# A change to a kernel

A Trainium2 kernel in raw Bass. Each change is traced through the code before it is run; then its result is given, and at the end why.

## The inputs

From the reference program:

~~~python
D_MODEL = 1024
BATCH = 1
SEQ = 1024
DEPTH = 1
DEC_BATCH = 8
DEC_SEQ = 8
PAST_LEN = 1024
PAGE_SIZE = 128
HEAD_DIM = 64
N_ATT_HEADS = 8
ATT_WIDTH = N_ATT_HEADS * HEAD_DIM
N_ML_HEADS = 8
ML_WIDTH = N_ML_HEADS * HEAD_DIM
DIL_GROUPS = ((128, 1), (512, 4), (2048, 16))
W_MAX = max(w for w, _ in DIL_GROUPS)
ML_CHUNK = 64
CONV_W = 4
N_MEM = 256
N_X_HEADS = 4
X_HEAD_DIM = D_MODEL // N_X_HEADS
D_FF = -(-8 * D_MODEL // (3 * 256)) * 256
RMS_EPS = 1e-6
NEG_INIT = -1e30
PROJ_SPLITS = (ATT_WIDTH, ATT_WIDTH, ATT_WIDTH, 2 * ML_WIDTH, ML_WIDTH, ML_WIDTH, N_ML_HEADS, N_ML_HEADS)
N_IN = sum(PROJ_SPLITS)
kernel_name = 'hybrid_dilated_attn_mlstm_decoder_step'
~~~

The reference program's inputs, by name, type and shape:

~~~text
x_prompt: float32 [1, 1024, 1024]
x_sample: float32 [8, 8, 1024]
mem_prompt: float32 [1, 256, 1024]
cache_win_k: float32 [8, 1024, 8, 64]
cache_win_v: float32 [8, 1024, 8, 64]
cache_mem_k: float32 [8, 256, 4, 256]
cache_mem_v: float32 [8, 256, 4, 256]
state_conv: float32 [8, 3, 1024]
state_mlstm_C: float32 [8, 8, 64, 64]
state_mlstm_n: float32 [8, 8, 64]
state_mlstm_m: float32 [8, 8]
g_mix: float32 [1024]
w_in: float32 [1024, 3600]
conv_w: float32 [4, 1024]
conv_b: float32 [1024]
b_ig: float32 [8]
b_fg: float32 [8]
b_og: float32 [512]
g_attn_out: float32 [512]
g_mlstm_out: float32 [512]
w_out: float32 [1024, 1024]
g_cross: float32 [1024]
g_mem: float32 [1024]
w_cq: float32 [1024, 1024]
w_ck: float32 [1024, 1024]
w_cv: float32 [1024, 1024]
w_co: float32 [1024, 1024]
g_ffn: float32 [1024]
w_gate: float32 [1024, 2816]
w_up: float32 [1024, 2816]
w_down: float32 [2816, 1024]
g_final: float32 [1024]
~~~

## The kernel

This version passes the check below. Parts that the changes do not touch are left out, as marked.

~~~python
from contextlib import ExitStack
import numpy as np
import concourse.bass as bass
from concourse import mybir
F32 = mybir.dt.float32
F32R = mybir.dt.float32r
ALU = mybir.AluOpType
ACT = mybir.ActivationFunctionType
AX_X = mybir.AxisListType.X
P = 128
D = 1024
KB = D // P
SEQ = 1024
DB, DT = 8, 8
NS = DB * DT
N = SEQ + NS
TT = 9
PAST = 1024
H, HD = 8, 64
NP = H // 2
AW = H * HD
NMEM, XH, XD = 256, 4, 256
# ... lines 23 to 27 left out
CHUNKS = ((0, 384), (384, 384), (768, 320))
NC = SEQ // P
G_MIX, G_CROSS, G_MEM, G_FFN, G_FINAL = 0, 8, 16, 24, 32
G_ATT, G_ML, CONV_W, CONV_B, B_OG, N_PAR = 40, 44, 48, 80, 88, 92
# ... lines 32 to 44 left out
    for pair in range(DB // 2):
# ... lines 46 to 68 left out
def build(nc, A, O):
    with ExitStack() as ctx:
        def sem(name):
            return ctx.enter_context(nc.semaphore(name))
        PS = ctx.enter_context(nc.psum_tensor("psum", [P, 8, 512], F32))
        BASE = 16512
        AT = {"ident": 0, "ones": 128, "params_T": 256, "eps": 352, "small": 360, "sample_q_wide": 512,
              "sample_k_new": 2560, "sample_v_new": 2816, "scratch": 3328, "weights": 7680, "x_hi": 13824, "x_lo": 22528,
              "wide": 31232, "end": 52992}
        def sb(name, *shape, at=None, dt=F32):
            at = AT[name] if at is None else at
            return nc.alloc_sbuf_tensor_at(name, list(shape), dt, offset=BASE + 4 * at)
        HB = sb("wide", P, AT["end"] - AT["wide"])
        XT0 = sb("residual_T_first", P, KB * N, at=AT["wide"])
        BIG = KB * N
        XTF = sb("residual_T", P, KB * N, at=AT["wide"] + BIG + 4352)
        XHI, XLO = (sb(n, P, KB * N, dt=F32R) for n in ("x_hi", "x_lo"))
        XN = sb("work_1", P, KB * N, at=AT["x_hi"])
        XW = sb("work_2", P, KB * N, at=AT["x_lo"])
        WRT = sb("weights_work", P, 6144, at=AT["weights"])
        RAW = sb("weights_raw", P, 2 * KB * P, at=AT["weights"])
        WHI = sb("weights_hi", P, 2 * KB * P, at=AT["weights"] + 2 * KB * P, dt=F32R)
        WLO = sb("weights_lo", P, 2 * KB * P, at=AT["weights"] + 4 * KB * P, dt=F32R)
        GHI = sb("hidden_hi", P, 6 * N, at=AT["wide"], dt=F32R)
        GLO = sb("hidden_lo", P, 6 * N, at=AT["wide"] + 6 * N, dt=F32R)
        SC = sb("scratch", P, 4352)
        IDENT = sb("ident", P, P)
        ONES = sb("ones", P, P)
        PAR = sb("params_T", P, N_PAR)
        EPSC = sb("eps", P, 1)
# ... lines 99 to 103 left out
        def cut(t, start, *shape):
            n = int(np.prod(shape))
            v = t[:, start:start + n]
            if len(shape) == 2:
                return v.rearrange("p (a b) -> p a b", b=shape[1])
            if len(shape) == 3:
                return v.rearrange("p (a b c) -> p a b c", b=shape[1], c=shape[2])
            return v
        XT = cut(XTF, 0, KB, N)
        x0 = cut(XT0, 0, KB, N)
        xn = cut(XN, 0, KB, N)
        xhi, xlo = cut(XHI, 0, KB, N), cut(XLO, 0, KB, N)
        cat = cut(HB, 0, KB, N)
        raw = cut(RAW, 0, 2, KB, P)
        whi, wlo = cut(WHI, 0, 2, KB, P), cut(WLO, 0, 2, KB, P)
        ghi, glo = cut(GHI, 0, 6, N), cut(GLO, 0, 6, N)
        nsq = cut(SC, 0, 2, N)
        nacc = cut(SC, 2 * N, N)
        nr = cut(SC, 3 * N, N)
        silu_g = cut(SC, 0, 2, N)
        phase_done = sem("phase_done")
        act_step, dve_step, pool_step = sem("act_step"), sem("dve_step"), sem("pool_step")
        w_landed = [sem(f"w_landed{i}") for i in range(2)]
        w_high, w_split = sem("w_high"), sem("w_split")
        n_high, n_half, n_low = sem("norm_high"), sem("norm_product"), sem("norm_low")
        z_ready, z_taken = sem("z_ready"), sem("z_taken")
        sq_ready, sq_summed, bcast_ready, rnorm_ready, norm_done = (
            sem("sq_ready"), sem("sq_summed"), sem("bcast_ready"), sem("rnorm_ready"),
            sem("norm_done"))
# ... lines 133 to 139 left out
        class Chain:
# ... lines 141 to 146 left out
            def meet(self):
                self.phase += 1
                self.eng.drain().then_inc(phase_done, 1)
# ... lines 150 to 196 stand in the diff
                for w, part in ((whi, 0), (whi, 1), (wlo, 0)):
                    for c, (t0, n) in enumerate(chunks):
# ... lines 199 to 205 stand in the diff
                    pe.wait_ge(z_taken, i * 2 + (n0 - ffn_blocks + s - 1))
                products(s, x, nk, chunks, before).then_inc(z_ready, 1)
# ... lines 208 to 230 stand in the diff
                nc.scalar.activation(nsq[:, (j0 + k) % 2, 0:cols], src[:, k, 0:cols], ACT.Square).then_inc(sq_ready, 1)
            act.wait_ge(bcast_ready, r0 + 1)
            chain = chains["act"]
            for c, (t0, w) in enumerate(CHUNKS):
                w = min(w, cols - t0)
                if w > 0:
                    last = nc.scalar.activation(nr[:, t0:t0 + w], PS[:, c, 0:w], ACT.Ln, bias=EPSC[:, 0:1],
                                                scale=1.0 / (nb * P))
            chain(last)
# ... lines 240 to 246 stand in the diff
                dve.wait_ge(sq_ready, j0 + k + 1)
                if k:
                    dve.wait_ge(sq_summed, j0 + k)
                    nc.vector.tensor_tensor(nacc[:, 0:cols], nacc[:, 0:cols], nsq[:, (j0 + k) % 2, 0:cols],
                                            ALU.add).then_inc(sq_summed, 1)
                else:
                    nc.vector.tensor_copy(nacc[:, 0:cols], nsq[:, (j0 + k) % 2, 0:cols]).then_inc(sq_summed, 1)
            meanwhile()
            dve.wait_ge(rnorm_ready, r0 + 1)
            def scaled(k, out):
                return nc.vector.scalar_tensor_tensor(out=out, in0=src[:, k, 0:cols], scalar=PAR[:, gain + k:gain + k + 1],
                                                      in1=nr[:, 0:cols], op0=ALU.mult, op1=ALU.mult)
            if not isinstance(dst, tuple):
                for k in range(nb):
                    last = scaled(k, dst[:, k, 0:cols])
                last.then_inc(norm_done, 1)
                return
            hi, lo = dst
            dve.wait_ge(sq_summed, j0 + nb)
            for k in range(nb + 1):
                if k < nb:
                    if k >= 2:
                        dve.wait_ge(n_low, s0 + k - 1)
                    scaled(k, nsq[:, k % 2, 0:cols]).then_inc(n_half, 1)
                if k:
                    dve.wait_ge(n_high, s0 + k)
                    nc.vector.tensor_tensor(lo[:, k - 1, 0:cols], nsq[:, (k - 1) % 2, 0:cols], hi[:, k - 1, 0:cols].bitcast(F32),
                                            ALU.subtract).then_inc(n_low, 1)
            dve.wait_ge(n_low, s0 + nb)
# ... lines 276 to 283 stand in the diff
                    mm = nc.tensor.matmul(PS[:, c, 0:w], ONES[:, :], nacc[:, t0:t0 + w], start=True, stop=True)
            mm.then_inc(bcast_ready, 1)
        def normed(pe, r0, s0):
            def before(k):
                if k == 0:
                    pe.wait_ge(rnorm_ready, r0 + 1)
                pe.wait_ge(n_low, s0 + k + 1)
            return before
# ... lines 292 to 334 left out
        aq, ak, av = (cut(HB, BIG + j * NP * N, NP, N) for j in range(3))
        akv = cut(HB, BIG + NP * N, 2 * NP, N)
        vtok = cut(HB, NP * N, TT - 1, AW)
        xt_stored, xt_back = sem("xt_stored"), sem("xt_back")
        AW0 = BIG + 2 * NP * N
# ... lines 340 to 346 stand in the diff
        k_stored = [sem(f"k_stored{i}") for i in range(4)]
        def kv_turn_tensor(pe):
            for g in range(2 * TT):
                t, which = g // 2, g % 2
# ... lines 351 to 356 left out
        def kv_turn_scalar(act):
            act.wait_ge(xt_stored, 16)
            for g in range(2 * TT):
                t, which = g // 2, g % 2
# ... lines 361 to 414 left out
        UNITS = [(h, qb) for h in range(H) for qb in range(NC)]
        GROUPS = [(u, g) for u, (h, qb) in enumerate(UNITS) for g in range((qb + 4) // 4)]
        after = {u: sum(1 for v, _ in GROUPS if v <= u) for u in range(len(UNITS))}
# ... lines 418 to 489 left out
            def take(u):
                h, qb = UNITS[u]
                for g in range((qb + 4) // 4):
                    n = after[u - 1] + g if u else g
                    w = min(4, qb + 1 - 4 * g) * P
                    act.wait_ge(pt_ready, n + 1)
                    if g == 0 and u >= 2:
                        act.wait_ge(o_ready, u - 1)
                    nc.scalar.activation(prob_T[u % 2][:, 512 * g:512 * g + w], PS[:, 4 + n % 2, 0:w], ACT.Copy).then_inc(pt_taken, 1)
# ... lines 499 to 521 left out
        qk = cut(HB, BIG, 2 * NP, N)
        mv = cut(HB, BIG + 2 * NP * N, NP, N)
        sig_o = cat[:, NP:2 * NP, :]
# ... lines 525 to 536 left out
        cols = cut(XN, ML0 + 2824, TT, 4, H)
        colx = cut(XN, ML0 + 3112, TT, 3, H)
        dec = cut(XN, ML0 + 3328, NP, NC + DB)
        bgate = cut(XN, ML0 + 3392, 2)
        mrow = cut(XN, ML0 + 3404, NC + DB)
        dkrow = cut(XN, ML0 + 3420, NC + DB)
# ... lines 543 to 554 stand in the diff
        conv_x = cut(XW, 0, KB, DB, 11)
        state_rows = cut(XW, 704, D)
# ... lines 557 to 565 left out
        def ml_tables(sp):
            sp.wait_ge(phase_done, 4 * PH["ml_proj"])
            with nc.allow_non_contiguous_dma(reason="small tables and columns"):
                for dst, src in ((head_sel.rearrange("p a b -> p (a b)"), A["head_sel"]),
                                 (pair_sel[0:H].rearrange("p a b -> p (a b)"), A["pair_sel"]),
# ... lines 571 to 577 stand in the diff
        gw_zeroed, gw_high, gw_split = sem("gw_zeroed"), sem("gw_high"), sem("gw_split")
        def gates_split(dve):
            dve.wait_ge(gw_landed, 32)
            nc.vector.tensor_copy(whi[:, 0], gate_w).then_inc(gw_high, 1)
            dve.wait_ge(gw_high, 1)
            nc.vector.tensor_tensor(wlo[:, 0], gate_w, whi[:, 0].bitcast(F32), ALU.subtract).then_inc(gw_split, 1)
        def gates_tensor(pe):
            pe.wait_ge(gw_split, 1)
            products(0, (xhi, xlo), KB, CHUNKS).then_inc(gate_ready, 1)
# ... lines 587 to 600 stand in the diff
            for g in range(TT + 5):
# ... lines 602 to 1217 left out
        mem_T = cut(HB, 2048, KB, NMEM)
        mvT = cut(HB, 4096, KB, NMEM)
# ... lines 1220 to 1230 stand in the diff
            for g in range(4):
                t, half = g // 2, g % 2
# ... lines 1233 to 1235 left out
        def mem_turn_vector(dve):
            for g in range(4):
# ... lines 1238 to 1243 stand in the diff
                for j in range(4):
                    mm = nc.tensor.transpose(PS[:, g, j * P:(j + 1) * P], src[:, 4 * half + j, t * P:(t + 1) * P], IDENT[:, :])
                mm.then_inc(mkv_turned, 1)
        def mkv_turn_scalar(act):
            for g in range(8):
                dst, t, half = (mk_tok, mv_tok)[g // 4], g % 4 // 2, g % 2
# ... lines 1250 to 1256 left out
        cq = cat
# ... lines 1258 to 1299 left out
            def high(t):
                act.wait_ge(xo_ready, t + 1)
                nc.scalar.activation(xhi[:, :, t * P:(t + 1) * P], PS[:, 6:8, :].rearrange("p a (j n) -> p (a j) n", j=4), ACT.Copy)\
                    .then_inc(xo_high, 1)
# ... lines 1304 to 1330 left out
            def low(t):
                dve.wait_ge(xo_high, t + 1)
                nc.vector.tensor_tensor(xlo[:, :, t * P:(t + 1) * P], out8, xhi[:, :, t * P:(t + 1) * P].bitcast(F32), ALU.subtract)\
                    .then_inc(xo_taken, 1)
# ... lines 1335 to 1435 left out
        def xsample_scalar(act):
# ... lines 1437 to 1446 left out
            for quad in range(2):
# ... lines 1448 to 1459 left out
                for k in range(KB):
                    out, src = sample_out(quad, k, xhi)
                    last = nc.scalar.activation(out, src, ACT.Copy)
                last.then_inc(yo_high, 1)
        def xsample_vector(dve):
            for quad in range(2):
# ... lines 1466 to 1471 left out
                nc.vector.tensor_scalar(yl[:, :], yl[:, :], xrec[:, 0:1], None, ALU.mult).then_inc(yn_ready, 1)
                dve.wait_ge(yo_high, quad + 1)
                for k in range(KB):
# ... lines 1475 to 1481 stand in the diff
                    pe.wait_ge(w_split, i * 2 + (n0 + s + 1))
                    if first:
# ... lines 1484 to 1534 stand in the diff
        def out_tensor(pe):
# ... lines 1536 to 1551 left out
        def out_store(sp):
# ... lines 1553 to 1558 left out
                    sp.dma_start(O["y_s"].rearrange("b t d -> (b t) d"), yst[0:NS, t % 4, :]).then_inc(y_stored[t % 4], 16)
# ... lines 1560 to 1567 stand in the diff
        count = 0
        for name, blocks in (("aq", 4), ("akv", 8), ("qk", 8), ("mv", 4), ("mo", 4), ("out", 8), ("mk", 8), ("mv2", 8), ("cq", 8),
                             ("co", 8), *((f"{x}{g}", 2 * n if x == "ffn" else KB) for g, n in enumerate(FGROUPS) for x in ("ffn", "down"))):
# ... lines 1571 to 1582 stand in the diff
            load_inputs(sp)
            win = A["w_in"]
# ... lines 1585 to 1605 left out
            sp.wait_ge(phase_done, 4 * PH["win"])
            sp.dma_start(XTF[:, :], XT_DRAM).then_inc(xt_back, 16)
            proj_load(sp, [w_view(A["w_out"])], 8, NB["out"])
# ... lines 1609 to 1616 stand in the diff
                proj_load(sp, [w_view(A[w], q0 * P) for w in ("w_gate", "w_up")], 2 * nb, NB[f"ffn{g}"])
                proj_load(sp, [w_view(A["w_down"], 0, q0 * P, nb)], KB, NB[f"down{g}"], nb)
# ... lines 1619 to 1621 left out
        @block.tensor
        def _(pe):
# ... lines 1624 to 1631 stand in the diff
            c.meet()
# ... lines 1633 to 1638 left out
            proj_tensor(pe, (xhi, xlo), 8, NB["qk"])
            proj_tensor(pe, (xhi, xlo), 4, NB["mv"])
            proj_tensor(pe, (xhi, xlo), 4, NB["mo"])
# ... lines 1642 to 1655 left out
            norm_tensor(pe, 4, N, *J["att"])
            norm_tensor(pe, 4, N, *J["ml"])
            proj_tensor(pe, (xhi, xlo), 8, NB["out"], before_first=normed(pe, J["ml"][1], J["att"][2]))
# ... lines 1659 to 1686 stand in the diff
        @block.scalar
# ... lines 1688 to 1705 stand in the diff
            c.meet()
# ... lines 1707 to 1712 left out
            chunk_scalar(act, [NC])
# ... lines 1714 to 1742 stand in the diff
        @block.vector
# ... lines 1744 to 1753 stand in the diff
            c.meet()
# ... lines 1755 to 1763 stand in the diff
            c.meet()
# ... lines 1765 to 1772 left out
            c.meet()
# ... lines 1774 to 1817 stand in the diff
                elif name == "conv_state":
# ... lines 1819 to 1856 left out
~~~

## The check

Each version is built for the chip and then run in the instruction-level simulator with its race detector on. The run must end, and the outputs must be finite and agree with the reference within bounds. A version can fail by a data race, a semaphore race, a deadlock, NaN or inf, wrong values, a read of memory that it has not written, or a refusal by the build. The simulator fills memory that was never written with NaN and refuses most reads of bytes that still belong to an earlier tile. The race detector takes semaphore waits and drains, with what follows from them, as order. Queue order serves between TensorE's matmuls and transposes, except in the row-tile case below; on another engine it does not order a compute instruction's write after an earlier compute instruction's read, whatever the distance. It also counts as data races, when nothing orders them, two engines on one PSUM bank and 32-partition quadrant, reads included; two matmuls from different row tiles of one tiling mode into one bank and quadrant; and two Pool instructions in which different Q7 cores both read or both write the same 16 partitions, the cores being counted from each operand's start partition. A wait on an engine's compute instruction covers its earlier compute instructions. Most reads of SBUF or PSUM bytes last written under another tensor's name are refused, padding included.

## Change 1, to the kernel above

~~~diff
--- before.py
+++ after.py
@@ -150,47 +150,48 @@
                 self.eng.wait_ge(phase_done, 4 * self.phase)
         def w_view(w, c0=0, r0=0, nk=KB):
             return w[r0:r0 + nk * P, :].rearrange("(k p) n -> p k n", p=P)[:, :, c0:]
-        def proj_load(sp, views, blocks, n0, nk=KB):
+        def proj_load(sp, views, blocks, n0, nk=KB, start=0):
             m = len(views)
-            def block(i, s):
-                c = i * 2 + s if m == 1 else i
-                sp.dma_start(raw[:, s, 0:nk], views[s % m][:, :, bass.ds(c * P, P)]).then_inc(w_landed[s], 16)
-            if n0 == 0:
-                block(0, 0)
-                block(0, 1)
-            with sp.Fori(1 if n0 == 0 else 0, blocks // 2) as i:
-                for s in range(2):
-                    sp.wait_ge(w_split, i * 2 + (n0 + s - 1))
-                    block(i, s)
-        def split_block(dve, i, s, n0, nk, first=False):
-            dve.wait_ge(w_landed[s], i * 16 + (16 * (n0 // 2) + 16))
-            if not first:
-                dve.wait_ge(z_ready, i * 2 + (n0 + s - 1))
-            nc.vector.tensor_copy(whi[:, s, 0:nk, :], raw[:, s, 0:nk, :]).then_inc(w_high, 1)
-            dve.wait_ge(w_high, i * 2 + (n0 + s + 1))
-            nc.vector.tensor_tensor(wlo[:, s, 0:nk, :], raw[:, s, 0:nk, :], whi[:, s, 0:nk, :].bitcast(F32), ALU.subtract)\
+            for j in range(start, blocks):
+                b = n0 + j
+                if b >= 2:
+                    sp.wait_ge(w_split, b - 1)
+                sp.dma_start(raw[:, b % 2, 0:nk], views[j % m][:, :, (j // m) * P:(j // m + 1) * P]).then_inc(w_landed[b % 2], 16)
+        def split_at(dve, b, nk=KB):
+            w = b % 2
+            dve.wait_ge(w_landed[w], 16 * (b // 2 + 1))
+            if b >= 2:
+                dve.wait_ge(z_ready, b - 1)
+            nc.vector.tensor_copy(whi[:, w, 0:nk, :], raw[:, w, 0:nk, :]).then_inc(w_high, 1)
+            dve.wait_ge(w_high, b + 1)
+            nc.vector.tensor_tensor(wlo[:, w, 0:nk, :], raw[:, w, 0:nk, :], whi[:, w, 0:nk, :].bitcast(F32), ALU.subtract)\
                 .then_inc(w_split, 1)
-        def split_first(dve, n0, nk=KB):
-            split_block(dve, 0, 0, n0, nk, n0 == 0)
-            split_block(dve, 0, 1, n0, nk, n0 == 0)
-        def proj_split(dve, blocks, n0, start=0):
-            with dve.Fori(start, blocks // 2) as i:
-                split_block(dve, i, 0, n0, KB)
-                split_block(dve, i, 1, n0, KB)
-        def proj_split_add(dve, dst, blocks, n0, nk=KB, split_next=lambda: None):
-            def add(i, s):
-                dve.wait_ge(z_ready, i * 2 + (n0 + s + 1))
+        def take(dve, dst, j, b, nr, scale, chunks):
+            dve.wait_ge(z_ready, b + 1)
+            for c, (t0, w) in enumerate(chunks):
+                out, src, r = dst[:, j, t0:t0 + w], PS[:, 3 * (b % 2) + c, 0:w], nr[:, t0:t0 + w]
+                if scale is None:
+                    last = nc.vector.tensor_tensor(out, src, r, ALU.mult)
+                else:
+                    last = nc.vector.scalar_tensor_tensor(out=out, in0=src, scalar=scale, in1=r, op0=ALU.mult, op1=ALU.mult)
+            last.then_inc(z_taken, 1)
+        def proj_split_take(dve, dst, blocks, n0, nr, ahead, scale=None, chunks=CHUNKS):
+            for j in range(blocks):
+                if j + 2 < blocks + ahead:
+                    split_at(dve, n0 + j + 2)
+                take(dve, dst, j, n0 + j, nr, scale, chunks)
+        def proj_split_add(dve, dst, blocks, n0, nk=KB, split_next=lambda s: None, after=lambda j: None):
+            for j in range(blocks):
+                if j + 2 < blocks:
+                    split_at(dve, n0 + j + 2, nk)
+                else:
+                    split_next(j + 2 - blocks)
+                dve.wait_ge(z_ready, n0 + j + 1)
                 for c, (t0, w) in enumerate(CHUNKS):
-                    out = dst[:, bass.ds(i * 2 + s, 1), t0:t0 + w]
-                    last = nc.vector.tensor_tensor(out, PS[:, 3 * s + c:3 * s + c + 1, 0:w], out, ALU.add)
+                    out = dst[:, j, t0:t0 + w]
+                    last = nc.vector.tensor_tensor(out, PS[:, 3 * ((n0 + j) % 2) + c, 0:w], out, ALU.add)
                 last.then_inc(z_taken, 1)
-            with dve.Fori(0, blocks // 2 - 1) as i:
-                for s in range(2):
-                    split_block(dve, i, s, n0 + 2, nk)
-                    add(i, s)
-            split_next()
-            add(blocks // 2 - 1, 0)
-            add(blocks // 2 - 1, 1)
+                after(j)
         def products(s, x, nk, chunks, before=lambda k: None):
             for k in range(nk):
                 before(k)
@@ -199,7 +200,7 @@
                         mm = nc.tensor.matmul(PS[:, 3 * s + c, 0:n], w[:, s, k], x[part][:, k, t0:t0 + n],
                                               start=(k == 0 and w is whi and part == 0), stop=(k == nk - 1 and w is wlo))
             return mm
-        def proj_tensor(pe, x, blocks, n0, chunks=CHUNKS, nk=KB, ffn_blocks=0, before_first=None):
+        def proj_tensor(pe, x, blocks, n0, chunks=CHUNKS, nk=KB, ffn_blocks=0, before_first=None, before_second=lambda k: None):
             def block(i, s, first, before=lambda k: None):
                 pe.wait_ge(w_split, i * 2 + (n0 + s + 1))
                 if not first:
@@ -208,23 +209,59 @@
             peel = n0 == 0 or before_first is not None
             if peel:
                 block(0, 0, n0 == 0, before_first or (lambda k: None))
-                block(0, 1, n0 == 0)
+                block(0, 1, n0 == 0, before_second)
             with pe.Fori(1 if peel else 0, blocks // 2) as i:
                 block(i, 0, False)
                 block(i, 1, False)
-        def evac_block(act, dst, i, s, n0, scale=1.0, chunks=CHUNKS):
-            act.wait_ge(z_ready, i * 2 + (n0 + s + 1))
-            for c, (t0, w) in enumerate(chunks):
-                last = nc.scalar.activation(dst[:, bass.ds(i * 2 + s, 1), t0:t0 + w], PS[:, 3 * s + c:3 * s + c + 1, 0:w],
-                                            ACT.Copy, scale=scale)
-            last.then_inc(z_taken, 1)
-        def proj_evac(act, dst, blocks, n0, scale=1.0, chunks=CHUNKS):
-            with act.Fori(0, blocks // 2) as i:
-                evac_block(act, dst, i, 0, n0, scale, chunks)
-                evac_block(act, dst, i, 1, n0, scale, chunks)
-        def norm_scalar(act, src, hi, nb, cols, j0, r0, s0):
-            if r0:
-                act.wait_ge(norm_done, r0)
+        def square(act, src, k, cols, j0):
+            if j0 + k >= 2:
+                act.wait_ge(sq_summed, j0 + k - 1)
+            nc.scalar.activation(nsq[:, (j0 + k) % 2, 0:cols], src[:, k, 0:cols], ACT.Square).then_inc(sq_ready, 1)
+        def add_square(dve, acc, k, cols, j0):
+            dve.wait_ge(sq_ready, j0 + k + 1)
+            if k:
+                dve.wait_ge(sq_summed, j0 + k)
+                nc.vector.tensor_tensor(acc[:, 0:cols], acc[:, 0:cols], nsq[:, (j0 + k) % 2, 0:cols], ALU.add).then_inc(sq_summed, 1)
+            else:
+                nc.vector.tensor_copy(acc[:, 0:cols], nsq[:, (j0 + k) % 2, 0:cols]).then_inc(sq_summed, 1)
+        def high(src, hi, k, cols, gain):
+            nc.scalar.activation(hi[:, k, 0:cols], src[:, k, 0:cols], ACT.Copy, scale=PAR[:, gain + k:gain + k + 1]).then_inc(n_high, 1)
+        def low(dve, src, hi, lo, k, cols, gain, s0):
+            dve.wait_ge(n_high, s0 + k + 1)
+            nc.vector.scalar_tensor_tensor(out=lo[:, k, 0:cols], in0=src[:, k, 0:cols], scalar=PAR[:, gain + k:gain + k + 1],
+                                           in1=hi[:, k, 0:cols].bitcast(F32), op0=ALU.mult, op1=ALU.subtract).then_inc(n_low, 1)
+        HALF = SEQ // 2
+        sums_taken, tail_ready = sem("sums_taken"), sem("sums_tail_ready")
+        def sums_tensor(pe, acc, summed, sums):
+            pe.wait_ge(summed, sums)
+            for h in range(2):
+                mm = nc.tensor.matmul(PS[:, 6 + h, :], ONES[:, :], acc[:, h * HALF:(h + 1) * HALF], start=True, stop=True)
+            mm.then_inc(bcast_ready, 1)
+        def sums_tail_tensor(pe, acc, n):
+            pe.wait_ge(sums_taken, n + 1)
+            nc.tensor.matmul(PS[:, 6, 0:NS], ONES[:, :], acc[:, SEQ:N], start=True, stop=True).then_inc(tail_ready, 1)
+        def rnorm_scalar(act, r0, n):
+            act.wait_ge(bcast_ready, r0 + 1)
+            for h in range(2):
+                last = nc.scalar.activation(nr[:, h * HALF:(h + 1) * HALF], PS[:, 6 + h, :], ACT.Ln, bias=EPSC[:, 0:1], scale=1.0 / D)
+            last.then_inc(sums_taken, 1)
+            act.wait_ge(tail_ready, n + 1)
+            chains["act"](nc.scalar.activation(nr[:, SEQ:N], PS[:, 6, 0:NS], ACT.Ln, bias=EPSC[:, 0:1], scale=1.0 / D))
+            nc.scalar.activation(nr[:, :], nr[:, :], ACT.Exp, scale=-0.5).then_inc(rnorm_ready, 1)
+        def sums_hooks(pe, acc, summed, sums, n, first, tail, s0=None):
+            def before(k):
+                if s0 is not None:
+                    pe.wait_ge(n_low, s0 + k + 1)
+                if k == first:
+                    sums_tensor(pe, acc, summed, sums)
+                if k == tail:
+                    sums_tail_tensor(pe, acc, n)
+            return before
+        def lows(pe, s0):
+            return lambda k: pe.wait_ge(n_low, s0 + k + 1)
+        def norm_scalar(act, src, hi, nb, cols, j0, r0, s0, h0, done):
+            if done:
+                act.wait_ge(norm_done, done)
             for k in range(nb):
                 if j0 + k >= 2:
                     act.wait_ge(sq_summed, j0 + k - 1)
@@ -240,7 +277,7 @@
             nc.scalar.activation(nr[:, 0:cols], nr[:, 0:cols], ACT.Exp, scale=-0.5).then_inc(rnorm_ready, 1)
             if hi is not None:
                 for k in range(nb):
-                    act.wait_ge(n_half, s0 + k + 1)
+                    act.wait_ge(n_half, h0 + k + 1)
                     nc.scalar.activation(hi[:, k, 0:cols], nsq[:, k % 2, 0:cols], ACT.Copy).then_inc(n_high, 1)
         def norm_vector(dve, src, dst, nb, cols, gain, j0, r0, s0, meanwhile=lambda: None):
             for k in range(nb):
@@ -276,8 +313,7 @@
             nc.vector.memset(SMALL[:, 41:42], 0.0).then_inc(norm_done, 1)
         def norm_tensor(pe, nb, cols, j0, r0, s0):
             pe.wait_ge(sq_summed, j0 + nb)
-            if r0:
-                pe.wait_ge(rnorm_ready, r0)
+            pe.wait_ge(rnorm_ready, r0)
             for c, (t0, w) in enumerate(CHUNKS):
                 w = min(w, cols - t0)
                 if w > 0:
@@ -340,7 +376,7 @@
         att_tok = cut(HB, AW0, NC, AW)
         bias_tab = cut(WRT, 4096, 2, SEQ)
         logit = cut(SC, 0, 3, SEQ)
-        prob_T = cut(SC, 3 * SEQ, SEQ), cut(WRT, 2048, SEQ)
+        prob_T = cut(HB, 2 * SEQ, SEQ), cut(WRT, 2048, SEQ)
         k_stage = cut(WRT, 0, 4, AW)
         q_pad = cut(HB, 0, 2, SEQ)
         kv_turned, kv_taken, q_padded = sem("kv_turned"), sem("kv_taken"), sem("q_padded")
@@ -543,12 +579,12 @@
         m_out = cut(XN, ML0 + 3436, DB + 1)
         ktok = cut(XW, 0, TT, AW)
         gate_w = cut(SC, 0, KB, P)
-        g_raw = [cut(SC, (1 + j) * N, N) for j in range(2)]
+        g_raw = cut(SC, N, N)
         gb, gm, gw = (cut(SC, j * N, N) for j in range(3))
         gu = cut(XW, TT * AW, N)
         rows4 = cut(WRT, 0, N)
         gi, gf = cut(WRT, N, N), cut(WRT, 2 * N, N)
-        conv_acc = cut(SC, 0, N), cut(SC, 3 * N, N)
+        conv_acc = cut(SC, 0, N), cut(SC, 2 * N, N)
         conv_tail = SMALL[:, 72:96].rearrange("p (k j) -> p k j", k=KB)
         conv_s = cut(XW, 1728, KB, DB, DT)
         tail_stage = cut(WRT, 3 * N, D)
@@ -571,7 +607,7 @@
                                  (causal, A["causal"]), (sample_causal[0:NS], A["sample_causal"]),
                                  (restart[0:H], A["restart"]), (batch_sel[0:NS], A["batch_sel"]),
                                  (bgate[0:H, 0:1], A["b_ig"].rearrange("(a b) -> a b", b=1)),
-                                 (bgate[0:H, 1:2], A["b_fg"].rearrange("(a b) -> a b", b=1)),
+                                 (bgate[32:32 + H, 0:1], A["b_fg"].rearrange("(a b) -> a b", b=1)),
                                  (mrow[0:H, NC:NC + DB], A["state_mlstm_m"].rearrange("b h -> h b")),
                                  (state_rows[0:DB * 3], A["state_conv"].rearrange("b j c -> (b j) c"))):
                     sp.dma_start(dst, src).then_inc(ml_landed, 16)
@@ -587,14 +623,14 @@
         def gates_vector(dve):
             dve.wait_ge(gate_ready, 1)
             for c, (t0, w) in enumerate(CHUNKS):
-                nc.vector.tensor_copy(g_raw[0][0:H, t0:t0 + w], PS[0:H, c, 0:w])
-                last = nc.vector.tensor_copy(g_raw[1][0:H, t0:t0 + w], PS[32:32 + H, c, 0:w])
+                for r in (slice(0, H), slice(32, 32 + H)):
+                    last = nc.vector.tensor_tensor(g_raw[r, t0:t0 + w], PS[r, c, 0:w], nr[r, t0:t0 + w], ALU.mult)
             last.then_inc(gates_read, 1)
         gates_read = sem("gates_read")
         def gate_bias_vector(dve):
             dve.wait_ge(ml_landed, 160)
-            for j, g in enumerate((gi, gf)):
-                nc.vector.tensor_scalar(g[0:H], g_raw[j][0:H], bgate[0:H, j:j + 1], None, ALU.add)
+            for g, r in (gi, slice(0, H)), (gf, slice(32, 32 + H)):
+                nc.vector.tensor_scalar(g[0:H], g_raw[r], bgate[r, 0:1], None, ALU.add)
         ct_turned, ct_taken = sem("ct_turned"), sem("ct_taken")
         def conv_state_tensor(pe):
             pe.wait_ge(ml_landed, 160)
@@ -1220,11 +1256,13 @@
         mk_tok = cut(sb("mem_k_tok", P, 2 * D, at=AT["sample_q_wide"]), 0, 2, D)
         mkT = cut(HB, BIG, KB, NMEM)
         mv_tok = cut(HB, BIG + 2048, 2, D)
-        mhi, mlo = cut(XHI, 0, KB, NMEM), cut(XLO, 0, KB, NMEM)
+        mhi = cut(sb("mem_hi", P, KB * NMEM, at=AT["wide"] + 6144, dt=F32R), 0, KB, NMEM)
+        mlo = cut(sb("mem_lo", P, KB * NMEM, at=AT["wide"], dt=F32R), 0, KB, NMEM)
+        macc, mnr = cut(SC, 512, NMEM), cut(SC, N + 512, NMEM)
         mem_landed, mem_turned, mkv_turned, mkv_taken = (
             sem(n) for n in ("mem_landed", "mem_turned", "mkv_turned", "mkv_taken"))
         def mem_load(sp):
-            sp.wait_ge(norm_done, J["ml"][1] + 1)
+            sp.wait_ge(norm_done, 2)
             sp.dma_start(mem_tok[:, :, :], A["mem_prompt"][0].rearrange("(t p) d -> p t d", p=P)).then_inc(mem_landed, 16)
         def mem_turn_tensor(pe):
             pe.wait_ge(mem_landed, 16)
@@ -1238,6 +1276,13 @@
                 t, half = g // 2, g % 2
                 dve.wait_ge(mem_turned, g + 1)
                 nc.vector.tensor_copy(mem_T[:, 4 * half:4 * half + 4, t * P:(t + 1) * P], PS[:, g, :].rearrange("p (j n) -> p j n", j=4))
+        def mem_sums_tensor(pe):
+            pe.wait_ge(sq_summed, J["mem"][0] + KB)
+            nc.tensor.matmul(PS[:, 6, 0:NMEM], ONES[:, :], macc, start=True, stop=True).then_inc(bcast_ready, 1)
+        def mem_rnorm_scalar(act):
+            act.wait_ge(bcast_ready, J["mem"][1] + 1)
+            chains["act"](nc.scalar.activation(mnr, PS[:, 6, 0:NMEM], ACT.Ln, bias=EPSC[:, 0:1], scale=1.0 / D))
+            nc.scalar.activation(mnr, mnr, ACT.Exp, scale=-0.5).then_inc(rnorm_ready, 1)
         def mkv_turn_tensor(pe):
             for g in range(8):
                 src, t, half = (mkT, mvT)[g // 4], g % 4 // 2, g % 2
@@ -1475,7 +1520,9 @@
                     (hi, src), (lo, _) = sample_out(quad, k, xhi), sample_out(quad, k, xlo)
                     last = nc.vector.tensor_tensor(lo, src, hi.bitcast(F32), ALU.subtract)
                 last.then_inc(yo_taken, 1)
-        gate_taken, up_taken, h_high, h_low = sem("gate_taken"), sem("up_taken"), sem("hidden_high"), sem("hidden_low")
+        gate_taken, up_taken, silu_done, prod_ready, h_high, h_low = (
+            sem("gate_taken"), sem("up_taken"), sem("silu_done"), sem("prod_ready"), sem("hidden_high"), sem("hidden_low"))
+        up_r = cut(SC, 2 * N, N)
         def ffn_tensor(pe, nb, n0, q0, others, before_first=lambda k: None):
             def pair(i, first, before=lambda k: None):
                 for s in range(2):
@@ -1484,51 +1531,43 @@
                         pe.wait_ge(z_taken, others + s - 1)
                     else:
                         pe.wait_ge((gate_taken, up_taken)[s], i + q0)
-                    products(s, (xhi, xlo), KB, CHUNKS, before).then_inc(z_ready, 1)
+                    products(s, (xhi, xlo), KB, CHUNKS, (lambda k: None) if s else before).then_inc(z_ready, 1)
             pair(0, True, before_first)
             with pe.Fori(1, nb) as i:
                 pair(i, False)
         def down_tensor(pe, nb, n0, q0):
             pe.wait_ge(gate_taken, q0 + nb)
             proj_tensor(pe, (ghi, glo), KB, n0, nk=nb, ffn_blocks=2 * (q0 + nb), before_first=lambda k: pe.wait_ge(h_low, q0 + k + 1))
-        def ffn_scalar(act, nb, n0, q0):
-            def pair(i, s, first):
-                act.wait_ge(z_ready, i * 4 + (n0 + 2 * s + 1))
-                if not first:
-                    act.wait_ge(h_low, i * 2 + (q0 + s - 1))
+        def ffn_scalar(act, nb, q0):
+            for i in range(nb):
+                q = q0 + i
+                act.wait_ge(gate_taken, q + 1)
+                nc.scalar.activation(silu_g[:, q % 2], silu_g[:, q % 2], ACT.Silu).then_inc(silu_done, 1)
+                act.wait_ge(prod_ready, q + 1)
+                nc.scalar.activation(ghi[:, i], silu_g[:, q % 2], ACT.Copy).then_inc(h_high, 1)
+        def ffn_vector(dve, nb, n0, q0):
+            for i in range(nb):
+                q, gate, up = q0 + i, n0 + 2 * i, n0 + 2 * i + 1
+                nk = KB if i + 1 < nb else nb
+                split_at(dve, gate + 2, nk)
+                dve.wait_ge(z_ready, gate + 1)
+                if q >= 2:
+                    dve.wait_ge(h_low, q - 1)
                 for c, (t0, w) in enumerate(CHUNKS):
-                    last = nc.scalar.activation(silu_g[:, s, t0:t0 + w], PS[:, c, 0:w], ACT.Silu)
+                    last = nc.vector.tensor_tensor(silu_g[:, q % 2, t0:t0 + w], PS[:, c, 0:w], nr[:, t0:t0 + w], ALU.mult)
                 last.then_inc(gate_taken, 1)
-                act.wait_ge(up_taken, i * 2 + (q0 + s + 1))
-                nc.scalar.activation(ghi[:, bass.ds(i * 2 + s, 1), :], silu_g[:, s:s + 1, :], ACT.Copy).then_inc(h_high, 1)
-            if q0 == 0:
-                pair(0, 0, True)
-                pair(0, 1, True)
-            with act.Fori(1 if q0 == 0 else 0, nb // 2) as i:
-                pair(i, 0, False)
-                pair(i, 1, False)
-        def ffn_vector(dve, nb, n0, q0):
-            def split_pair(i, s):
-                for which in range(2):
-                    split_block(dve, i * 2, which, n0 + 2 * s, KB)
-            def combine(i, s):
-                dve.wait_ge(z_ready, i * 4 + (n0 + 2 * s + 2))
-                dve.wait_ge(gate_taken, i * 2 + (q0 + s + 1))
+                split_at(dve, up + 2, nk)
+                dve.wait_ge(z_ready, up + 1)
+                if q >= 1:
+                    dve.wait_ge(prod_ready, q)
                 for c, (t0, w) in enumerate(CHUNKS):
-                    last = nc.vector.tensor_tensor(silu_g[:, s, t0:t0 + w], PS[:, 3 + c, 0:w], silu_g[:, s, t0:t0 + w], ALU.mult)
+                    last = nc.vector.tensor_tensor(up_r[:, t0:t0 + w], PS[:, 3 + c, 0:w], nr[:, t0:t0 + w], ALU.mult)
                 last.then_inc(up_taken, 1)
-                dve.wait_ge(h_high, i * 2 + (q0 + s + 1))
-                nc.vector.tensor_tensor(glo[:, bass.ds(i * 2 + s, 1), :], silu_g[:, s:s + 1, :],
-                                        ghi[:, bass.ds(i * 2 + s, 1), :].bitcast(F32), ALU.subtract).then_inc(h_low, 1)
-            with dve.Fori(0, nb // 2 - 1) as i:
-                split_pair(i, 1)
-                combine(i, 0)
-                split_pair(i + 1, 0)
-                combine(i, 1)
-            split_pair(nb // 2 - 1, 1)
-            combine(nb // 2 - 1, 0)
-            split_first(dve, n0 + 2 * nb, nb)
-            combine(nb // 2 - 1, 1)
+                dve.wait_ge(up_taken, q + 1)
+                dve.wait_ge(silu_done, q + 1)
+                nc.vector.tensor_tensor(silu_g[:, q % 2], silu_g[:, q % 2], up_r, ALU.mult).then_inc(prod_ready, 1)
+                dve.wait_ge(h_high, q + 1)
+                nc.vector.tensor_tensor(glo[:, i], silu_g[:, q % 2], ghi[:, i].bitcast(F32), ALU.subtract).then_inc(h_low, 1)
         yst = cut(HB, 0, 4, D)
         y_turned, y_taken = sem("y_turned"), sem("y_taken")
         y_stored = [sem(f"y_stored{i}") for i in range(4)]
@@ -1560,8 +1599,8 @@
             for s in range(4):
                 sp.wait_ge(y_stored[s], 16 * len(range(s, TT, 4)))
         order = ["turn", "att_proj", "kv", "att", "ml_proj", "conv_state", "conv", "gates", "chunks", "sample",
-                 "win", "out", "mem_turn", "mem_proj", "mkv", "cq", "cross", "xsample", "co",
-                 "ffn_down", "final_norm", "end"]
+                 "win", "out", "mem_turn", "mem_proj", "mkv", "cq", "cross", "xsample",
+                 "final_norm", "end"]
         PH = {name: i + 1 for i, name in enumerate(order)}
         groups = [(n, sum(FGROUPS[:g])) for g, n in enumerate(FGROUPS)]
         NB = {}
@@ -1571,12 +1610,31 @@
             NB[name] = count
             count += blocks
         MCH = ((0, NMEM),)
-        J = {}
-        j = 0
-        for r, (name, nb) in enumerate((("x", 8), ("att", 4), ("ml", 4), ("mem", 8), ("cross", 8), ("ffn", 8), ("final", 8))):
-            J[name] = (j, r, j)
-            j += nb
+        J = {"x": (0, 0, 0), "att": (0, 1, 8), "ml": (4, 2, 12), "cross": (8, 4, 24), "mem": (16, 3, 16), "ffn": (24, 5, 32),
+             "final": (32, 6, 40)}
         chains = {}
+        px, px_square = cut(HB, BIG, N), cut(HB, BIG + N, N)
+        px_ready, x_squared, x_summed = sem("pool_squares"), sem("x_squared"), sem("x_summed")
+        def x_squares_pool(pool):
+            chain = chains["pool"]
+            chain(nc.gpsimd.tensor_tensor(px, x0[:, 4], x0[:, 4], ALU.mult))
+            for k in range(5, KB):
+                chain(nc.gpsimd.tensor_tensor(px_square, x0[:, k], x0[:, k], ALU.mult))
+                last = nc.gpsimd.tensor_tensor(px, px, px_square, ALU.add)
+                if k + 1 < KB:
+                    chain(last)
+            last.then_inc(px_ready, 1)
+        def x_sum_vector(dve):
+            for k in range(4):
+                dve.wait_ge(x_squared, k + 1)
+                if k:
+                    dve.wait_ge(x_summed, k)
+                    nc.vector.tensor_tensor(nacc, nacc, nsq[:, k % 2], ALU.add).then_inc(x_summed, 1)
+                else:
+                    nc.vector.tensor_copy(nacc, nsq[:, 0]).then_inc(x_summed, 1)
+            dve.wait_ge(px_ready, 1)
+            dve.wait_ge(x_summed, 4)
+            nc.vector.tensor_tensor(nacc, nacc, px, ALU.add).then_inc(x_summed, 1)
         block = ctx.enter_context(nc.Block())
         @block.sync
         def _(sp):
@@ -1609,8 +1667,9 @@
             mem_load(sp)
             proj_load(sp, [w_view(A["w_ck"])], 8, NB["mk"])
             proj_load(sp, [w_view(A["w_cv"])], 8, NB["mv2"])
+            proj_load(sp, [w_view(A["w_cq"])], 2, NB["cq"])
             mkv_store(sp)
-            proj_load(sp, [w_view(A["w_cq"])], 8, NB["cq"])
+            proj_load(sp, [w_view(A["w_cq"])], 8, NB["cq"], start=2)
             xsample_load(sp)
             proj_load(sp, [w_view(A["w_co"])], 8, NB["co"])
             for g, (nb, q0) in enumerate(groups):
@@ -1624,8 +1683,7 @@
             c = chains["pe"] = Chain(pe, None)
             turn_tensor(pe)
             c.meet()
-            norm_tensor(pe, KB, N, *J["x"])
-            proj_tensor(pe, (xhi, xlo), 4, NB["aq"], before_first=normed(pe, *J["x"][1:]))
+            proj_tensor(pe, (xhi, xlo), 4, NB["aq"], before_first=lows(pe, J["x"][2]), before_second=sums_hooks(pe, nacc, x_summed, 5, 0, 3, 5))
             proj_tensor(pe, (xhi, xlo), 8, NB["akv"])
             c.meet()
             kv_turn_tensor(pe)
@@ -1659,28 +1717,25 @@
             c.meet()
             mem_turn_tensor(pe)
             c.meet()
-            norm_tensor(pe, KB, NMEM, *J["mem"])
-            proj_tensor(pe, (mhi, mlo), 8, NB["mk"], MCH, before_first=normed(pe, *J["mem"][1:]))
+            proj_tensor(pe, (mhi, mlo), 8, NB["mk"], MCH, before_first=lows(pe, J["mem"][2]),
+                        before_second=lambda k: mem_sums_tensor(pe) if k == 6 else None)
             proj_tensor(pe, (mhi, mlo), 8, NB["mv2"], MCH)
             c.meet()
             mkv_turn_tensor(pe)
             c.meet()
-            norm_tensor(pe, KB, N, *J["cross"])
-            proj_tensor(pe, (xhi, xlo), 8, NB["cq"], before_first=normed(pe, *J["cross"][1:]))
+            proj_tensor(pe, (xhi, xlo), 8, NB["cq"], before_first=sums_hooks(pe, nacc, sq_summed, J["cross"][0] + KB, 1, 0, 2, J["cross"][2]))
             c.meet()
             cross_tensor(pe)
             c.meet()
             xsample_tensor(pe)
             c.meet()
             proj_tensor(pe, (xhi, xlo), 8, NB["co"])
-            c.meet()
-            norm_tensor(pe, KB, N, *J["ffn"])
+            ffn_first = sums_hooks(pe, nacc, sq_summed, J["ffn"][0] + KB, 2, 3, 5, J["ffn"][2])
             for g, (nb, q0) in enumerate(groups):
-                ffn_tensor(pe, nb, NB[f"ffn{g}"], q0, NB["ffn0"] + g * KB,
-                           (lambda k: None) if g else normed(pe, *J["ffn"][1:]))
+                ffn_tensor(pe, nb, NB[f"ffn{g}"], q0, NB["ffn0"] + g * KB, (lambda k: None) if g else ffn_first)
                 down_tensor(pe, nb, NB[f"down{g}"], q0)
-            c.meet()
-            norm_tensor(pe, KB, N, *J["final"])
+            sums_tensor(pe, nacc, sq_summed, J["final"][0] + KB)
+            sums_tail_tensor(pe, nacc, 3)
             c.meet()
             out_tensor(pe)
             c.meet()
@@ -1688,18 +1743,20 @@
         def _(act):
             c = chains["act"] = Chain(act, act_step)
             c.meet()
-            norm_scalar(act, x0, xhi, KB, N, *J["x"])
-            proj_evac(act, aq, 4, NB["aq"], HD ** -0.5)
-            proj_evac(act, akv, 8, NB["akv"])
+            for k in range(KB):
+                high(x0, xhi, k, N, G_MIX)
+            for k in range(4):
+                if k >= 2:
+                    act.wait_ge(x_summed, k - 1)
+                nc.scalar.activation(nsq[:, k % 2], x0[:, k], ACT.Square).then_inc(x_squared, 1)
+            rnorm_scalar(act, J["x"][1], 0)
             c.meet()
             kv_turn_scalar(act)
             c.meet()
             att_scalar(act)
             att_turn_scalar(act)
             c.meet()
-            proj_evac(act, qk, 8, NB["qk"])
             for j in range(2 * NP):
-                evac_block(act, (mv, sig_o)[j // NP], j % NP // 2, j % 2, NB[("mv", "mo")[j // NP]])
                 conv_silu(act, j)
             c.meet()
             conv_state_scalar(act)
@@ -1714,29 +1771,44 @@
             c.meet()
             win_scalar(act)
             c.meet()
-            norm_scalar(act, cat, xhi, 4, N, *J["att"])
-            norm_scalar(act, cat[:, NP:, :], xhi[:, NP:, :], 4, N, *J["ml"])
-            c.meet()
-            c.meet()
-            norm_scalar(act, mem_T, mhi, KB, NMEM, *J["mem"])
-            proj_evac(act, mkT, 8, NB["mk"], chunks=MCH)
-            proj_evac(act, mvT, 8, NB["mv2"], chunks=MCH)
+            norm_scalar(act, cat, xhi, 4, N, *J["att"], 0, 0)
+            norm_scalar(act, cat[:, NP:, :], xhi[:, NP:, :], 4, N, *J["ml"], 4, 1)
+            for k in range(KB):
+                act.wait_ge(z_taken, NB["out"] + k + 1)
+                square(act, XT, k, N, J["cross"][0])
+            c.meet()
+            c.meet()
+            for k in range(KB):
+                high(mem_T, mhi, k, NMEM, G_MEM)
+            for k in range(KB):
+                square(act, mem_T, k, NMEM, J["mem"][0])
+            mem_rnorm_scalar(act)
+            for k in range(KB):
+                high(XT, xhi, k, N, G_CROSS)
             c.meet()
             mkv_turn_scalar(act)
             c.meet()
-            norm_scalar(act, XT, xhi, KB, N, *J["cross"])
-            proj_evac(act, cq, 8, NB["cq"], XD ** -0.5)
+            rnorm_scalar(act, J["cross"][1], 1)
             c.meet()
             cross_scalar(act)
             c.meet()
             xsample_scalar(act)
             c.meet()
-            c.meet()
-            norm_scalar(act, XT, xhi, KB, N, *J["ffn"])
+            for k in range(KB):
+                act.wait_ge(z_taken, NB["co"] + k + 1)
+                if k + 1 < KB:
+                    square(act, XT, k, N, J["ffn"][0])
+            high(XT, xhi, 0, N, G_FFN)
+            square(act, XT, KB - 1, N, J["ffn"][0])
+            for k in range(1, KB):
+                high(XT, xhi, k, N, G_FFN)
+            rnorm_scalar(act, J["ffn"][1], 2)
             for g, (nb, q0) in enumerate(groups):
-                ffn_scalar(act, nb, NB[f"ffn{g}"], q0)
-            c.meet()
-            norm_scalar(act, XT, None, KB, N, *J["final"])
+                ffn_scalar(act, nb, q0)
+            for k in range(KB):
+                act.wait_ge(z_taken, NB[f"down{len(groups) - 1}"] + k + 1)
+                square(act, XT, k, N, J["final"][0])
+            rnorm_scalar(act, J["final"][1], 3)
             c.meet()
             out_scalar(act)
             c.meet()
@@ -1744,10 +1816,15 @@
         def _(dve):
             c = chains["dve"] = Chain(dve, dve_step)
             turn_vector(dve)
-            c.meet()
-            norm_vector(dve, x0, (xhi, xlo), KB, N, G_MIX, *J["x"], lambda: split_first(dve, NB["aq"]))
-            proj_split(dve, 4, NB["aq"], 1)
-            proj_split(dve, 8, NB["akv"])
+            split_at(dve, NB["aq"])
+            c.meet()
+            for k in range(KB):
+                low(dve, x0, xhi, xlo, k, N, G_MIX, J["x"][2])
+            split_at(dve, NB["aq"] + 1)
+            x_sum_vector(dve)
+            dve.wait_ge(rnorm_ready, J["x"][1] + 1)
+            proj_split_take(dve, aq, 4, NB["aq"], nr, 2, HD ** -0.5)
+            proj_split_take(dve, akv, 8, NB["akv"], nr, 0)
             c.meet()
             c.meet()
             att_vector(dve)
@@ -1755,9 +1832,13 @@
             nc.vector.memset(gate_w[:, :, :], 0.0).then_inc(gw_zeroed, 1)
             gates_split(dve)
             gates_vector(dve)
-            proj_split(dve, 8, NB["qk"])
+            split_at(dve, NB["qk"])
+            split_at(dve, NB["qk"] + 1)
+            proj_split_take(dve, qk, 8, NB["qk"], nr, 2)
             for j in range(2 * NP):
-                split_block(dve, j // 2, j % 2, NB["mv"], KB)
+                if j + 2 < 2 * NP:
+                    split_at(dve, NB["mv"] + j + 2)
+                take(dve, (mv, sig_o)[j // NP], j % NP, NB["mv"] + j, nr, None, CHUNKS)
                 conv_block(dve, j)
             c.meet()
             gate_bias_vector(dve)
@@ -1774,44 +1855,73 @@
             win_vector(dve)
             c.meet()
             norm_vector(dve, cat, (xhi, xlo), 4, N, G_ATT, *J["att"])
-            norm_vector(dve, cat[:, NP:, :], (xhi[:, NP:, :], xlo[:, NP:, :]), 4, N, G_ML, *J["ml"],
-                        lambda: split_first(dve, NB["out"]))
+            def split_out():
+                split_at(dve, NB["out"])
+                split_at(dve, NB["out"] + 1)
+            norm_vector(dve, cat[:, NP:, :], (xhi[:, NP:, :], xlo[:, NP:, :]), 4, N, G_ML, *J["ml"], split_out)
             dve.wait_ge(xt_back, 16)
-            proj_split_add(dve, XT, 8, NB["out"])
+            def sum_cross(j):
+                if j:
+                    add_square(dve, nacc, j - 1, N, J["cross"][0])
+            proj_split_add(dve, XT, 8, NB["out"], KB, lambda s: split_at(dve, NB["mk"] + s), sum_cross)
+            add_square(dve, nacc, KB - 1, N, J["cross"][0])
             c.meet()
             mem_turn_vector(dve)
             c.meet()
-            norm_vector(dve, mem_T, (mhi, mlo), KB, NMEM, G_MEM, *J["mem"], lambda: split_first(dve, NB["mk"]))
-            proj_split(dve, 8, NB["mk"], 1)
-            proj_split(dve, 8, NB["mv2"])
-            c.meet()
-            c.meet()
-            norm_vector(dve, XT, (xhi, xlo), KB, N, G_CROSS, *J["cross"], lambda: split_first(dve, NB["cq"]))
-            proj_split(dve, 8, NB["cq"], 1)
+            for k in range(KB):
+                low(dve, mem_T, mhi, mlo, k, NMEM, G_MEM, J["mem"][2])
+            for k in range(KB):
+                add_square(dve, macc, k, NMEM, J["mem"][0])
+            dve.wait_ge(rnorm_ready, J["mem"][1] + 1)
+            for j in range(2 * KB):
+                split_at(dve, NB["mk"] + j + 2)
+                take(dve, (mkT, mvT)[j // KB], j % KB, NB["mk"] + j, mnr, None, MCH)
+                if j % 2:
+                    low(dve, XT, xhi, xlo, j // 2, N, G_CROSS, J["cross"][2])
+            c.meet()
+            c.meet()
+            dve.wait_ge(rnorm_ready, J["cross"][1] + 1)
+            proj_split_take(dve, cq, 8, NB["cq"], nr, 0, XD ** -0.5)
             c.meet()
             cross_vector(dve)
             c.meet()
             xsample_vector(dve)
             c.meet()
-            split_first(dve, NB["co"])
-            proj_split_add(dve, XT, 8, NB["co"])
-            c.meet()
-            norm_vector(dve, XT, (xhi, xlo), KB, N, G_FFN, *J["ffn"], lambda: split_first(dve, NB["ffn0"]))
+            split_at(dve, NB["co"])
+            split_at(dve, NB["co"] + 1)
+            def sum_ffn(j):
+                if j:
+                    add_square(dve, nacc, j - 1, N, J["ffn"][0])
+            proj_split_add(dve, XT, 8, NB["co"], KB, lambda s: split_at(dve, NB["ffn0"] + s), sum_ffn)
+            low(dve, XT, xhi, xlo, 0, N, G_FFN, J["ffn"][2])
+            low(dve, XT, xhi, xlo, 1, N, G_FFN, J["ffn"][2])
+            add_square(dve, nacc, KB - 1, N, J["ffn"][0])
+            for k in range(2, KB):
+                low(dve, XT, xhi, xlo, k, N, G_FFN, J["ffn"][2])
+            dve.wait_ge(rnorm_ready, J["ffn"][1] + 1)
+            def sum_final(j):
+                if j:
+                    add_square(dve, nacc, j - 1, N, J["final"][0])
             for g, (nb, q0) in enumerate(groups):
                 ffn_vector(dve, nb, NB[f"ffn{g}"], q0)
-                def split_next():
-                    if g + 1 < len(groups):
-                        split_first(dve, NB[f"ffn{g + 1}"])
-                proj_split_add(dve, XT, KB, NB[f"down{g}"], nb, split_next)
-            c.meet()
-            norm_vector(dve, XT, xn, KB, N, G_FINAL, *J["final"])
+                if g + 1 < len(groups):
+                    proj_split_add(dve, XT, KB, NB[f"down{g}"], nb, lambda s: split_at(dve, NB[f"ffn{g + 1}"] + s))
+                else:
+                    proj_split_add(dve, XT, KB, NB[f"down{g}"], nb, after=sum_final)
+            add_square(dve, nacc, KB - 1, N, J["final"][0])
+            dve.wait_ge(rnorm_ready, J["final"][1] + 1)
+            for k in range(KB):
+                nc.vector.scalar_tensor_tensor(out=xn[:, k], in0=XT[:, k], scalar=PAR[:, G_FINAL + k:G_FINAL + k + 1],
+                                               in1=nr, op0=ALU.mult, op1=ALU.mult)
             c.meet()
             c.meet()
         @block.gpsimd
         def _(pool):
             c = chains["pool"] = Chain(pool, pool_step)
             for name in order:
-                if name == "kv":
+                if name == "att_proj":
+                    x_squares_pool(pool)
+                elif name == "kv":
                     q_wide_pool(pool)
                 elif name == "att":
                     att_pool(pool)
~~~

### Trace

1. Hunks in order.
- `proj_load`, `split_at`, `take`, `proj_split_take`, `proj_split_add`: unrolled; slot `b % 2` of `raw`/`whi`/`wlo`. Projections are now taken by VectorE, times `nr`.
- `proj_tensor` gains `before_second`. New `square`, `add_square`, `high`, `low`, `sums_*`, `rnorm_scalar` on banks 6 and 7, with `sums_taken`, `tail_ready`.
- `norm_scalar` gets `h0`, `done`; `norm_tensor` always waits `rnorm_ready`.
- `prob_T[0]` moves to HB 2048; `g_raw` becomes one buffer; `conv_acc[1]` moves to SC 2N; the `b_fg` bias lands at partition 32.
- `mhi`/`mlo` move into "wide"; `macc`, `mnr` lie in SC; `mem_load` waits 2.
- FFN: `silu_done`, `prod_ready`, `up_r`; ScalarE and VectorE roles are rewritten.
- `order` loses "co" and "ffn_down"; `J` is renumbered; Pool squares use `px`, `px_square`.
- The engine programs follow; `cq` is loaded in two parts.

2. Weight ring. Does block b overwrite a live slot? Load b waits `w_split >= b-1`, so split b-2 has finished reading `raw`. `split_at` waits `16 * (b // 2 + 1)`: b=0 and 1 wait 16, b=2 waits 32 on semaphore 0. The next load on a slot goes out only after that slot's split, so one DMA is in flight per semaphore. `z_ready >= b-1` means product b-2 is done, so `whi` is free, and the `w_high >= b+1` wait orders the subtraction. Closed.

3. Is each block split once? `aq`: 0 in turn, 1 after the lows, then 2 to 5 with ahead=2. `akv` starts at 4: its j+2 gives 6 to 11. `qk` at 12: 12 and 13 explicitly, then 14 to 21. `mv`/`mo` at 20: 22 to 27. `out` at 28: two explicit, then 30 to 35, then 36 and 37 through `split_next`. `mk` loop: 38 to 53, where 52 and 53 are `cq` 0 and 1, loaded before `mkv_store`. `cq`: 54 to 59, loaded by `start=2`. `co` at 60: 60, 61, 62 to 67, then ffn0's 68 and 69. No gap.

4. First projection. ScalarE runs eight highs, then four squares; VectorE lows follow `n_high`, then split 1, then `x_sum_vector`. PE block 0 needs only the lows; block 1 at k=3 waits `x_summed` 5, and at k=5 waits `sums_taken` 1. ScalarE gives that after its two `Ln`. VectorE waits `rnorm_ready` 1 and needs nothing from PE before that. No cycle.

5. Pool: `px` is HB BIG..BIG+N, which is `aq[0]`; `px_square` is `aq[1]`. Could a take overwrite them too soon? The last Pool add raises `px_ready`, after the chained writes. VectorE's read of `px` raises `x_summed` to 5; PE, ScalarE and `rnorm_ready` 1 follow before the take. All Pool operands start at partition 0, so each core keeps its own partitions. Closed.

6. SC is 4352 = 4N. `nr` is 3264..4352 and must live until `mo`. `logit` ends at 3072. The old `prob_T[0]` at 3072..4096 would have hit it; it now lies at HB 2048..3072, between `q_pad` (to 2048) and `vtok` (from 4352). `g_raw` is 1088..2176; `conv_acc` is 0..1088 and 2176..3264. `g_raw` survives the convolutions. Other scratch of the attention code is left out.

7. Gates. `tensor_tensor(g_raw[r], PS[r, c], nr[r])` has one PSUM input and equal start partitions. `gate_bias_vector` reads `g_raw[32:40]` with `bgate[32:40, 0:1]`, written by the altered DMA; the number of DMAs is unchanged, so 160 holds. gate_w's overwrite by the convolution follows `gw_split` and `gate_ready`. Closed.

8. `conv_block` reads `qk`, now written by VectorE itself. Is that read ordered? Its lines are left out. Any `z_taken` wait that named ScalarE's evacuation now names the take; at call j the count already stands at `NB["mv"] + j + 1`. No failure can be read from the printed lines.

9. Norm counters. `n_low`/`n_high`: x to 8, att 12, ml 16, mem 24, cross 32, ffn 40; starts in `J` are 8, 12, 16, 24, 32. `rnorm_ready`/`bcast_ready`: x 1, att 2, ml 3, mem 4, cross 5, ffn 6, final 7. `sq_summed`: att 4, ml 8, cross 16, mem 24, ffn 32, final 40, with cross run in the out phase before mem. `n_half` uses 0 and 4. `norm_done` now counts only att and ml, so `mem_load`'s 2 is right.

10. Out phase: ScalarE square k waits `z_taken >= 28+k+1`; VectorE `add_square(k)` comes after take k+1. At k=0, `sq_summed >= 7` already holds. The ring keeps moving.

11. Memory phase. `mem_T` 2048..4096, `mvT` 4096..6144, `mhi` 6144..8192, `mlo` 0..2048 and `mkT` 8704..10752 are disjoint. `mem_tok`'s place is left out; its last reader is the turn phase, before `mhi` and `mlo` are written. In SC, nsq's used parts are 0..256 and 1088..1344, `macc` 512..768, `mnr` 1600..1856; `nacc` at 2176 keeps the cross sum. PE block 37 at k=6 waits `sq_summed` 24, which needs no take. Cross highs overwrite `xhi`, which memory products no longer read.

12. Cross query: the sum at k=0 waits `sq_summed` 16, already passed; the tail at k=2 waits `sums_taken` 2 from ScalarE's first work in the phase. Banks 6 and 7 are apart from products' 0..5, and the tail overwrites bank 6 only after both `Ln`, so no bank is shared at once.

13. The meet after `co` is gone. Could ScalarE write `xhi` while PE reads it? `high(XT, xhi, 0...)` follows `z_taken >= NB["co"] + 8`, so all products are complete. VectorE's `low` 0 reads its own XT write through `n_high`. Square 7 waits `sq_summed >= 30`, passed at k=5. `add_square` 7 stands after low 1, whose high follows square 7. No cycle. PE's hook at k=3 waits sum 32, and at k=5 waits `sums_taken` 3. Fine.

14. FFN trips. q=0: gate written to `silu_g[0]`, silu in place, `up_r`, product, `prod_ready` 1, `ghi`, `glo`. `up_r` is `nacc`; its last PE reads precede `rnorm_ready` 6. q=1: `up_r` is rewritten after `prod_ready >= 1`. q=2: `silu_g[0]` is rewritten after `h_low >= 1`. Last q: the `gate+2` and `up+2` splits are down blocks 0 and 1 with `nk=nb`. Down block 0 waits `h_low`, which also covers the last `up_taken`. Next-group `ghi` writes follow a `z_ready` after all down products.

15. Final: squares wait `z_taken`, so `nsq` over `silu_g` is free; `nacc` over `up_r` is ordered by `prod_ready` and `h_high`. `xn` over `x_hi` comes after the last FFN products. `order` has 20 names; from "out" onward PE, ScalarE and VectorE each meet nine times, as the nine names require.

16. Split 0 writes `whi[:, 0]` (WRT 2048..3072) during the turn phase. Does staging share it? The staging lines are left out. `high` uses `ACT.Copy` with a per-partition scale; the Trainium skill allows pointer scale operands for ACTIVATE.

17. No fault follows from the printed lines. The riskiest new access is the reuse of `xhi` for FFN without a meet, closed by `act.wait_ge(z_taken, NB["co"] + k + 1)`. Remaining risk sits in the early split and unseen scratch in attention and convolution. The forecast is a pass.

Verdict before the run: it passes the check (chance of passing: 77 in 100).

### Result

The version deadlocked.

~~~text
DeadlockException: Deadlock detected!
simulate(): machine quiescent with 6 timeline(s) still parked — deadlock:
  Core 0: DVE waits for ACT, ACT waits for DVE.
  The program has branches, so an instruction said to be still to come may never run.
  Core 0: DVE is stuck at I-12645 (TensorCopy, kernel.py:226): sq_ready (Sem113) is 32 and must be >= 33. ACT I-9336 (Activation, kernel.py:219) would add 1, but comes 1 instruction after I-9335, where ACT is stuck; 7 more instructions would add to it.
  Core 0: ACT is stuck at I-9335 (EventSemaphore, just before kernel.py:219): z_taken (Sem112) is 94 and must be >= 137. DVE I-12654 (TensorTensor, kernel.py:192) would add 1, but comes 6 instructions after I-12645, where DVE is stuck; 5 more instructions would add to it.
  Core 0: PL is stuck at I-12913 (Drain): phase_done (Sem100) is 73 and must be >= 76. ACT I-9365 (Drain, just before kernel.py:1590) would add 1, but comes 22 instructions after I-9335, where ACT is stuck; 6 more instructions would add to it.
  Core 0: SP is stuck at I-599 (DMACopy, kernel.py:159): w_split (Sem107) is 140 and must be >= 141. DVE I-12650 (TensorTensor, kernel.py:167) would add 1, but comes 3 instructions after I-12645, where DVE is stuck; 3 more instructions would add to it.
  Core 0: PE is stuck at I-7884 (RegisterAlu, just before kernel.py:200): w_split (Sem107) is 140 and must be >= 141. DVE I-12650 (TensorTensor, kernel.py:167) would add 1, but comes 3 instructions after I-12645, where DVE is stuck; 3 more instructions would add to it.
~~~

## Trying a fix

DVE stands in `add_square` of the final norm: `sq_ready` is 32 and 33 must come from ScalarE's `square` 0. ACT stands just before it, at `act.wait_ge(z_taken, NB[f"down{len(groups) - 1}"] + k + 1)`, with 94 against 137. `NB` of the last down projection is 136, counting every weight block. But the FFN's 2 * 22 = 44 gate and up blocks raise `gate_taken` and `up_taken`, never `z_taken`. So 136 - 44 = 92 takes precede this projection; takes 0 and 1 make 94, and then `after(1)` waits for ACT. Even all eight takes give only 100. SP, PE and PL are stuck behind. The wait must subtract the FFN blocks, as `proj_tensor` does with `ffn_blocks`. The new waits at `NB["out"]` and `NB["co"]` precede the FFN and count correctly; `z_ready` and `w_split` count every block.

~~~diff
--- before.py
+++ after.py
@@ -1807,5 +1807,5 @@
                 ffn_scalar(act, nb, q0)
             for k in range(KB):
-                act.wait_ge(z_taken, NB[f"down{len(groups) - 1}"] + k + 1)
+                act.wait_ge(z_taken, NB[f"down{len(groups) - 1}"] - 2 * sum(FGROUPS) + k + 1)
                 square(act, XT, k, N, J["final"][0])
             rnorm_scalar(act, J["final"][1], 3)
~~~

Square k now waits for 93 + k, exactly the take of `XT` block k. `add_square` k stands after take k + 1, so neither engine waits on a later step of the other. The threshold is still late enough to order `nsq` after the last reads of `silu_g`. The remaining risk is the final norm and the output phase, which the deadlock hid: reuse of `nacc`, banks 6 and 7, and left-out output lines. Chance of passing: 88 in 100.

The patched version passed the check.

The run confirms the threshold `NB[f"down{len(groups) - 1}"] - 2 * sum(FGROUPS) + k + 1`, and with it the final norm and output phase that the deadlock had hidden; the patched version was not run on a chip. The patch cures the fault. Each square now waits for the take of its own `XT` block and for nothing later, so the overlap of squares with the last down projection is kept. One detail of the fix text is loose: `add_square` k stands after take k + 1 only for k up to 6; `add_square` 7 follows take 7, the last one.

## Why change 1 failed

The deciding rule comes from the code: a wait above every value that its counter's increments can reach before it never passes. The Trainium skill's page on debugging hangs names unsatisfiable semaphore waits as a cause of hangs, so a chip would hang too (not run).

Before the change no such threshold was needed. A `c.meet()` stood between the FFN and the final norm on each engine, and `norm_scalar` squared `XT` without waiting on `z_taken`.

The trace in hindsight. Step 15 went wrong. It closed the final phase with "squares wait `z_taken`" and never put a number on the threshold. In steps 10 and 13 the block index equals the `z_taken` count, because no FFN block has come before; in the final phase it does not.

Step 14 walked the FFN through `h_low`, `prod_ready` and `up_taken` without noting that `z_taken` stands still there. Step 17's "No fault follows from the printed lines" was therefore false too: the threshold and the printed increments of `z_taken` were there to be counted.

The printed code showed the offset three times: `ffn_tensor` is passed `NB["ffn0"] + g * KB` as `others`, `down_tensor` passes `ffn_blocks=2 * (q0 + nb)`, and `proj_tensor` subtracts it in `n0 - ffn_blocks + s - 1`. `D_FF` and `P` alone give the 22 hidden blocks, so the offset does not depend on the grouping, and the patched version subtracts it as `2 * sum(FGROUPS)`. Step 9's recount of the norm counters and step 15's meet count of nine hold.

To carry over. When a change adds a wait on a shared counter with a block index as its threshold, count that counter's actual increments up to the wait, especially after a phase such as this FFN whose blocks raise other semaphores instead.
